# A change to a kernel

A Trainium2 kernel in raw Bass. Each change is traced through the code before it is run; then its result is given, and at the end why.

## The inputs

From the reference program:

~~~python
D_MODEL = 1024
BATCH = 1
SEQ = 512
DEPTH = 1
HEAD_DIM = 64
NSA_HEADS = 8
NSA_KV_GROUPS = 2
SWA_HEADS = 8
SWA_KV_GROUPS = 2
FOX_HEADS = 8
MIX_WIDTH = 8 * HEAD_DIM
N_BRANCH = 3
Q_BLOCK = 128
CMP_LEN = 32
CMP_STRIDE = 16
CMP_HIDDEN = 256
SLC_LEN = 64
SLC_TOPK = 8
NSA_WINDOW = 256
SWA_WINDOW = 128
N_BUCKETS = 32
MAX_DISTANCE = 128
D_FF = 256 * ((8 * D_MODEL // 3 + 255) // 256)
CONV_WIDTH = 3
RMS_EPS = 1e-6
NEG_INF = -1e30
FORCE_SCORE = 1e9
N_QK_GAINS = 6
KV_A = NSA_KV_GROUPS * HEAD_DIM
KV_B = SWA_KV_GROUPS * HEAD_DIM
IN_SPLITS = (
    ('a_q', NSA_HEADS * HEAD_DIM), ('a_kc', KV_A), ('a_vc', KV_A), ('a_ks', KV_A), ('a_vs', KV_A),
    ('a_kw', KV_A), ('a_vw', KV_A), ('a_gate', NSA_HEADS * 3),
    ('b_q', SWA_HEADS * HEAD_DIM), ('b_k', KV_B), ('b_v', KV_B),
    ('c_q', FOX_HEADS * HEAD_DIM), ('c_k', FOX_HEADS * HEAD_DIM), ('c_v', FOX_HEADS * HEAD_DIM),
    ('c_f', FOX_HEADS),
    ('merge', N_BRANCH * D_MODEL),
)
DEPTH_2 = 2
def setup_inputs(seed=0):
    out = dict(first_inputs(seed))
    for name, value in second_inputs(seed + 1).items():
        if name != "x":
            out[name + "_2"] = value
    return out
def setup_inputs(seed=0):
    import zlib
    import numpy as np
    out = dict(_drawn_inputs(seed))
    spreads = {}
    factors = {'qk_gain': 2.922,
     'sinks': 7.727,
     'conv_b': 3.78,
     'b_ada_2': 2.752,
     'q_scale_2': 8.0,
     'k_scale_2': 8.0,
     'sgu_ln_g_2': 25.069,
     'sgu_ln_b_2': 25.059,
     'b_spatial_2': 25.528,
     'w_branch_a_2': 3.224}
    for name, (base, spread) in spreads.items():
        noise = np.random.default_rng([zlib.crc32(name.encode()), seed]).standard_normal(out[name].shape)
        drawn = base * np.exp(spread * noise) if base else spread * noise
        out[name] = jnp.asarray(drawn.astype(out[name].dtype))
    for name, factor in factors.items():
        out[name] = (out[name] * factor).astype(out[name].dtype)
    return out
~~~

## The kernel

This version passes the check below. Parts that the changes do not touch are left out, as marked.

~~~python
from contextlib import ExitStack
import numpy as np
import concourse.bass as bass
from concourse import mybir
F32 = mybir.dt.float32
R32 = mybir.dt.float32r
ACT = mybir.ActivationFunctionType
ALU = mybir.AluOpType
AX = mybir.AxisListType
P = 128
T = 512
TT = T // P
D = 1024
DK = D // P
# ... lines 15 to 21 left out
N_CMP = 31
CMP_HID = 256
L_TAB = 384
LAYERS = 2
# ... lines 26 to 29 left out
SHIFT1, SCALE1, GATE1, SHIFT2, SCALE2, GATE2 = [i * DK for i in range(6)]
# ... lines 31 to 34 left out
AT_ONES = 2 * MAX_NORMED - 2
# ... lines 36 to 41 left out
def shape_constants():
# ... lines 43 to 45 left out
    block = ((p // HD) == (c // HD)).astype(np.float32)
# ... lines 47 to 77 left out
    before = (np.arange(P)[:, None] < np.arange(P)[None, :]).astype(np.float32)
# ... lines 79 to 87 left out
    for first in (0, 32):
# ... lines 89 to 97 left out
def vectors_by_partition(given):
# ... lines 99 to 106 left out
    first = [twice(given["qk_gain"][0]), turned(given["norm_mix"][0]), turned(given["norm_ffn"][0])]
# ... lines 108 to 117 left out
class Chain:
    def __init__(self, sem, eng):
        self.sem, self.n, self.eng = sem, 0, eng
    def __call__(self, ins):
        ins.then_inc(self.sem, 1)
        self.n += 1
# ... lines 124 to 177 stand in the diff
        self.issued = 0
        total = [0] * self.slots
        self.need = []
        for c, parts in enumerate(chunks):
            total[c % self.slots] += 16 * len(parts)
            self.need.append(total[c % self.slots])
    def slot(self, c, k, n, at=0):
        return self.mem[:, c % self.slots, at:at + k * n].rearrange("p (k n) -> p k n", k=k)
    def run_ahead(self, sp, end):
        for c in range(self.issued, min(end + self.slots, len(self.chunks))):
            if c >= self.slots:
                sp.wait_ge(self.used, c - self.slots + 1)
            for at, k, n, part, src in self.chunks[c]:
                sp.dma_start(self.slot(c, k, n, at)[part], src).then_inc(self.loaded[c % self.slots], 16)
# ... lines 192 to 200 stand in the diff
    def __init__(self, prog, ctx, ring, pieces):
        self.ring, self.pieces = ring, pieces
        self.hi = prog.sb(ctx, "pieces_hi", [P, self.BUFFERS, 4, P], R32)
        self.lo = prog.sb(ctx, "pieces_lo", [P, self.BUFFERS, 4, P], R32)
# ... lines 205 to 213 left out
    def rest(self, dve, s, i):
# ... lines 215 to 218 left out
        if leaves:
            dve.wait_ge(s["lo_ready"], i + 1)
            dve.sem_inc(self.ring.used, 1)
# ... lines 222 to 229 left out
class Modulation:
    def __init__(self, prog, ctx, cond, first, end, buffers):
        self.buffers = buffers
        self.prog, self.cond, self.first, self.end = prog, cond, first, end
        self.views = [rows(prog.dram["w_ada_2"][j // ADA])[:, :, j % ADA * 512:(j % ADA + 1) * 512] for j in range(first, end)]
# ... lines 235 to 243 stand in the diff
        while 4 * self.n_loads < self.all_rows and 4 * (self.n_loads - self.buffers + 1) <= done:
            i = self.n_loads
            if i >= self.buffers:
                act.wait_ge(self.row, 4 * (i - self.buffers + 1))
            part = i % 2 * 4
            act.dma_start(self.mem[:, i % self.buffers, :, :],
                          self.views[i // 2][:, part:part + 4, :]).then_inc(self.loaded[i % self.buffers], 16)
            self.n_loads += 1
    def add_rows(self, dve, n):
        for r in range(self.n_rows, min(self.n_rows + n, self.all_rows)):
            j, k, i = r // DK, r % DK, r // 4
            if r % 4 == 0:
                dve.wait_ge(self.loaded[i % self.buffers], 16 * (i // self.buffers + 1))
            if k == 0 and j >= 2:
                dve.wait_ge(self.summed, j - 1)
            if k > 0:
                dve.wait_ge(self.row, r)
            w, acc, c = self.mem[:, i % self.buffers, r % 4, :], self.acc[:, j % 2, :], self.cond[:, k:k + 1]
            if k == 0:
                dve.tensor_scalar(acc, w, c, None, ALU.mult).then_inc(self.row, 1)
            else:
                dve.scalar_tensor_tensor(out=acc, in0=w, scalar=c, in1=acc, op0=ALU.mult, op1=ALU.add).then_inc(self.row, 1)
        self.n_rows = min(self.n_rows + n, self.all_rows)
    def sum_columns(self, pe, done):
        while self.n_sums < min(done, self.all_rows) // DK:
            j = self.n_sums
            pe.wait_ge(self.row, DK * (j + 1))
# ... lines 271 to 273 left out
            last.then_inc(self.summed, 1)
            self.n_sums += 1
    def finish(self, prog, mod, small):
        cols = slice(4 * self.first, 4 * self.end)
        with prog.stage("biased") as (block, s):
            @block.tensor
            def _(pe):
                self.sum_columns(pe, self.all_rows)
            @block.vector
            def _(dve):
                dve.wait_ge(self.summed, self.end - self.first)
                dve.tensor_tensor(mod[:, cols], self.bank[:, :], small[:, cols], ALU.add).then_inc(s["biased"], 1)
                if self.end == ADA * LAYERS:
                    dve.wait_ge(s["biased"], 1)
                    for l in range(LAYERS):
# ... lines 289 to 299 stand in the diff
    return w.rearrange("(k p) n -> p k n", p=P)
ALL, LEFT, RIGHT = slice(0, P), slice(0, HD), slice(HD, P)
class Heads:
    def __init__(self, tiles, normed, turned):
# ... lines 304 to 307 left out
        for n, (j, x, gain) in enumerate(normed):
            self.at_square.setdefault(2 * j + 3, []).append(n)
            self.at_sum.setdefault(2 * j + 4, []).append(n)
# ... lines 311 to 317 left out
def project_heads(prog, ring, tiles, h, end, normed, turned, tables=(), forget=None, sinks=None):
# ... lines 319 to 321 left out
    with ExitStack() as ctx:
# ... lines 323 to 341 left out
        with side as (block, s):
            @block.sync
            def _(sp):
                for table in made:
                    table.load(sp, s)
                if forget:
                    forget.load(sp, s)
                if sinks is not None:
                    sp.dma_start(sinks[:, 0, :], d["sinks"].to_broadcast([P, H])).then_inc(s["sinks_loaded"], 16)
                first = tiles[0][0]
                for i, table in enumerate(made):
                    ring.run_ahead(sp, first + i + 1)
                    table.write(sp, s)
                ring.run_ahead(sp, end)
            if forget:
                @block.gpsimd
                def _(pool):
                    forget.clear_rows(pool, s)
            @block.tensor
            def _(pe):
                def wait_emptied(j):
                    pe.wait_ge(s["emptied_dve"] if j % 2 == 0 else s["emptied_act"], j // 2 + 1)
                def sum_squares(n):
                    pe.wait_ge(s["squared"], n + 1)
                    first = AT_ONES - 2 * n
# ... lines 367 to 401 left out
            def _(act):
# ... lines 403 to 407 left out
                def square(n):
                    j, x, gain = normed[n]
# ... lines 410 to 479 left out
    def __init__(self, prog, ctx, line, tables, group, reach, order):
        self.prog, self.tables, self.group, self.order = prog, tables, group, order
        self.width = tables.shape[2]
        self.first = 1 + (H + 2) * order
        self.tab = prog.sb(ctx, f"tab_{order}", [33, H])
        self.hot = prog.sb(ctx, f"hot_{order}", [33, L_TAB])
        self.line = line
# ... lines 487 to 528 left out
    def __init__(self, prog, ctx, f, left, right):
        self.prog, self.f, self.left, self.right = prog, f, left, right
        self.fb = prog.sb(ctx, "fb", [H, 1])
        self.work = prog.sb(ctx, "work", [H, 3, T])
        self.minus = prog.sb(ctx, "minus", [P, T])
# ... lines 534 to 554 left out
        work, left, right, minus, prog = self.work, self.left, self.right, self.minus, self.prog
# ... lines 556 to 582 left out
def attention(prog, units, oT, loads=()):
# ... lines 584 to 587 left out
        summed = prog.ps(ctx, "summed", [P, 2, T])
# ... lines 589 to 600 left out
                def _(sp):
                    for dst, view in loads:
                        sp.dma_start(dst, view).then_inc(s["side_loaded"], 16)
                    sp.wait_ge(s["side_loaded"], 16 * len(loads))
# ... lines 605 to 699 left out
                        dve.tensor_scalar(probs, probs, a, x["factor"], ALU.mult, ALU.mult).then_inc(s["scaled"], 1)
# ... lines 701 to 715 left out
    return dict(q=q, k=k, n=n, v=v, tile=tile, opens=opens, closes=closes, bias=bias, extra=extra, sink=sink,
                minus_sink=minus_sink, factor=factor, first=first, last=last)
# ... lines 718 to 737 left out
    for which in range(2):
# ... lines 739 to 751 left out
    for part in range(2):
# ... lines 753 to 758 left out
def opening(prog, ring, params, x_tok, square, gather, xT, x_loaded, gain, heads_gains, query_scales, cond, h):
    nc, d = prog.nc, prog.dram
    hi, lo = h
    with ExitStack() as ctx:
# ... lines 763 to 768 left out
        with prog.stage(*[f"x_loaded_{t}" for t in range(TT)], "params_loaded", "square_loaded", "gather_loaded", "filled",
# ... lines 770 to 772 left out
            def _(sp):
                sp.dma_start(params[:, :], d["vectors"]).then_inc(s["params_loaded"], 16)
                for t in range(TT):
                    sp.dma_start(x_tok[:, t, :], d["x"][0, t * P:(t + 1) * P, :]).then_inc(s[f"x_loaded_{t}"], 16)
                sp.dma_start(square[:, :], d["cst_square"]).then_inc(s["square_loaded"], 16)
                sp.dma_start(gather[:, :], d["cst_norm"][:, 0:AT_SELECT]).then_inc(s["gather_loaded"], 16)
                sp.dma_start(select[:, :], d["cst_norm"][0:N_ROWS, AT_SELECT:NORM_W]).then_inc(s["gather_loaded"], 16)
                ring.run_ahead(sp, 0)
                sp.dma_start(xT[:, :, :], d["x_turned"]).then_inc(x_loaded, 16)
                sp.wait_ge(s["gather_loaded"], 32)
            @block.gpsimd
            def _(pool):
                pool.memset(prog.eps[:, :], RMS_EPS).then_inc(s["filled"], 1)
                pool.memset(prog.ones[:, :], 1.0)
                pool.memset(prog.ln_eps[:, :], LN_EPS)
                pool.memset(prog.zeros[:, :], 0.0)
                pool.wait_ge(s["gather_loaded"], 32)
                pool.tensor_copy(prog.select[:, :], select[:, :])
            @block.tensor
            def _(pe):
                pe.wait_ge(s["square_loaded"], 16)
                for m in range(DK):
                    side = m // 4
                    pe.wait_ge(s["scaled_dve"], 2 * side + 2)
                    pe.wait_ge(s["scaled_act"], 2 * side + 2)
                    for t in range(TT):
                        last = pe.transpose(banks[:, m, t * P:(t + 1) * P], x_hat[:, t, m * P:(m + 1) * P], prog.ident[:, :])
                    last.then_inc(s["turned"], 1)
            @block.scalar
            def _(act):
# ... lines 803 to 817 left out
                for m in range(DK):
                    act.wait_ge(s["turned"], m + 1)
                    act.activation(hi[:, m, :], banks[:, m, :], ACT.Copy, scale=gain[:, m:m + 1]).then_inc(s["hi_ready"], 1)
            @block.vector
            def _(dve):
# ... lines 823 to 834 left out
                for m in range(DK):
                    dve.wait_ge(s["hi_ready"], m + 1)
                    dve.scalar_tensor_tensor(out=lo[:, m, :], in0=banks[:, m, :], scalar=gain[:, m:m + 1],
                                             in1=hi[:, m, :].bitcast(F32), op0=ALU.mult, op1=ALU.subtract)
def first_block(prog, xT, mod, params, square):
    nc, d = prog.nc, prog.dram
# ... lines 841 to 844 left out
    with ExitStack() as ctx:
# ... lines 846 to 852 stand in the diff
        conv_w = small[:, at_taps:at_taps + 3 * FT].rearrange("p (i f) -> p i f", i=3)
# ... lines 854 to 856 left out
        with ExitStack() as mixers:
            oT = prog.sb(mixers, "oT", [P, 3, 4, T])
            heads = mixers.enter_context(ExitStack())
# ... lines 860 to 871 left out
            heads.close()
            with ExitStack() as merged:
# ... lines 874 to 876 left out
                residual_product(prog, ring, at["w_out"], y, xT, ada=ada, x_loaded=x_loaded,
                                 norm=(oT[:, 2, 0:3, :], norm_ffn, ffn_sums, *h))
                ada.finish(prog, mod, ada_small)
        with ExitStack() as ffn:
            spread = prog.sb(ffn, "spread", [P, T])
            ada = Modulation(prog, ffn, cond, ADA_MERGE, ADA * LAYERS, 3)
# ... lines 883 to 893 stand in the diff
    return [(chunk, w[:, :, start + i * P:start + (i + 1) * P], [(ALL, WHOLE, dst[:, i, :])])
            for i in range(dst.shape[1])]
def twin_tiles(ring, chunk, stride, start, dst, shifted=False):
    w = ring.slot(chunk, DK, stride)
    parts = []
    for g in range(2):
        parts.append((half(g), WHOLE, dst[LEFT, g, :]))
        if shifted:
            parts.append((half(g), slice(1, T), dst[RIGHT, g, 0:T - 1]))
        else:
            parts.append((half(g), WHOLE, dst[RIGHT, g, :]))
    return [(chunk, w[:, :, start:start + P], parts)]
def mixer_a(prog, ring, at, h, oT, gains, pos, tables_b):
    nc, d = prog.nc, prog.dram
    with ExitStack() as ctx:
# ... lines 909 to 935 left out
        for m in range(H // 2):
            for t in range(TT):
                tile = (m, slice(t * P, (t + 1) * P))
                for branch in range(3):
                    for h in (2 * m, 2 * m + 1):
# ... lines 941 to 957 left out
                        else:
                            n = 7 + 8 * t
                            first = 415 - P * t
                            units.append(unit(query, kcT[side, g, 0:n], n, [(n, vc[0:n, g, :])], tile,
                                              bias=tables[:, h, first:first + 16 * (n - 1) + 1:16],
                                              factor=factors[:, h:h + 1] if t == 0 else gate, **ends))
        attention(prog, units, oT[:, 0, :, :])
def compress(prog, ring, at, cT, kcT, vc, pos, gain, tables, near, w_tok, factors):
    nc, d = prog.nc, prog.dram
    with ExitStack() as ctx:
        w2 = prog.sb(ctx, "w2", [P, 2, 2, HD])
        window = prog.sb(ctx, "window", [P, 2, 16, 2 * N_CMP])
        hid = prog.sb(ctx, "hid", [P, 2, 2, 2 * N_CMP])
# ... lines 971 to 981 left out
        with prog.stage("loaded", "window_ready", "hidden_ready", "gelu_made", "hidden_turned", "gelu_ready", "keys_made", "out_ready", "keys_ready",
                        "squared", "summed", "root_ready", "rstd_ready", "spread_ready") as (block, s):
            @block.sync
            def _(sp):
                for which in range(2):
                    sp.dma_start(w2[:, which, :, :], rows(d["cmp_w2"][0, which], 2)).then_inc(s["loaded"], 16)
                ring.run_ahead(sp, at["cmp_w1"] + 2)
            @block.tensor
            def _(pe):
# ... lines 991 to 1018 left out
                first = AT_ONES
# ... lines 1020 to 1132 left out
def merge_branches(prog, ring, c0, h, oT, y, n_branch, ada=None):
# ... lines 1134 to 1155 left out
            def _(sp):
                ring.run_ahead(sp, c0 + n)
# ... lines 1158 to 1248 left out
def residual_product(prog, ring, c0, y, xT, factor=None, ada=None, x_loaded=None, norm=None):
# ... lines 1250 to 1262 left out
            def _(sp):
                ring.run_ahead(sp, c0 + 2)
            if norm:
                @block.gpsimd
                def _(pool):
                    pool.wait_ge(s["squared"], 1)
                    for m in range(1, DK - 1):
                        pool.wait_ge(s["squared"], m + 1)
                        if m >= 2:
                            pool.wait_ge(s["gathered"], m - 1)
                        pool.tensor_tensor(squares[:, 2, :], squares[:, 2, :], squares[:, m % 2, :],
                                           ALU.add).then_inc(s["gathered"], 1)
# ... lines 1275 to 1376 left out
                def _(sp):
                    ring.run_ahead(sp, c0 + (FH + 1) // 2)
                @block.gpsimd
                def _(pool):
                    if opens:
                        pool.wait_ge(s["spread_ready"], 1)
                    for m in range(FH):
                        pool.wait_ge(s["gelu_ready"], m + 1)
                        pool.tensor_tensor(taps[:, m % 2, :], taps[:, m % 2, :], spread[:, :],
                                           ALU.mult).then_inc(s["scaled"], 1)
# ... lines 1387 to 1497 left out
            banks = prog.ps(down, "down", [P, 4, T])
# ... lines 1499 to 1508 left out
                def _(sp):
                    ring.run_ahead(sp, c1 + DK // 2)
                @block.tensor
                def _(pe):
                    for m in range(DK):
                        if m >= 4:
                            pe.wait_ge(s["added"], m - 3)
                        for j, k in enumerate(starts):
                            split.product(pe, s, n * m + j, banks[:, m % 4, :], hid_hi, hid_lo, k, j == 0, j == n - 1)
                        ada.sum_columns(pe, ada_down + ADA_D * (m - 1))
                @block.scalar
                def _(act):
                    for i in range(n * DK):
                        if i % n == 0:
                            ada.load(act, ada_down + ADA_D * (i // n - 1))
                        split.round(act, s, i)
                @block.vector
                def _(dve):
                    def add(m):
                        dve.wait_ge(s["piece_used"], n * (m + 1))
                        dve.tensor_tensor(xT[:, m, :], banks[:, m % 4, :], xT[:, m, :], ALU.add).then_inc(s["added"], 1)
                    for m in range(DK):
                        for j in range(n):
                            split.rest(dve, s, n * m + j)
                        if m >= 1:
                            add(m - 1)
                        ada.add_rows(dve, ADA_D)
                    add(DK - 1)
# ... lines 1537 to 1540 left out
EXPERTS, TOP, GROUPS, TOP_GROUPS = 64, 8, 8, 4
FF = 256
# ... lines 1543 to 1574 left out
class Experts:
    WHOLE, FIRST, SECOND = range(3)
    def __init__(self, prog, ctx, l):
# ... lines 1578 to 1585 stand in the diff
        return self.mem[:, slot, 0:4 * DK * P].rearrange("p (h k n) -> p h k n", h=2, k=DK)
    def down(self, slot):
# ... lines 1588 to 1593 left out
    def load_up(self, sp, slot, e):
        for m in range(2):
            at = 2 * m * DK * P
            sp.dma_start(self.mem[:, slot, at:at + 2 * DK * P],
                         self.routed[m][self.l, e].rearrange("(p k) n -> p (k n)", p=P)).then_inc(self.up_loaded[slot], 16)
# ... lines 1599 to 1607 stand in the diff
        self.halves = (LEFT, RIGHT)
        self.seats = prog.sb(ctx, "seats", [P, 2, TT, P], R32)
        self.picked = prog.sb(ctx, "picked", [P, TT, 2, 4], R32)
# ... lines 1611 to 1617 stand in the diff
        if b == 1:
            for i, e in enumerate(es):
                dve.tensor_copy(self.picked[:, :, i:i + 1, :], info[:, :, bass.ds(e, 1), :])
        for t in range(TT):
            for i, e in enumerate(es):
                part = self.parts(b)[i]
                last = dve.tensor_scalar(self.seats[:, b, t, part], prog.count[:, 0:part.stop - part.start], firsts[i],
# ... lines 1625 to 1636 left out
    def keep_reads(self, dve, b, out):
        for i, part in enumerate(self.parts(b)):
            last = dve.tensor_scalar(self.read_at[part, b:b + 1], out[part, 4 * i:4 * i + 1], float(T), None, ALU.add)
        return last
    def keep_notes(self, dve, b, j, out):
        for i, part in enumerate(self.parts(b)):
            last = dve.tensor_copy(self.note[part, bass.ds(j, 1), :].rearrange("p a n -> p (a n)"),
                                   out[part, 4 * i + 1:4 * i + 4])
        return last
    def gather(self, prog, pool, b, last_token):
        return pool.indirect_dma_start(self.x[:, b, :], None, prog.dram["tokens"],
# ... lines 1648 to 1656 stand in the diff
    n_rows = N_ROWS
    with ExitStack() as ctx:
# ... lines 1659 to 1690 left out
        with prog.stage(*Split.SEMS, "gather_loaded", "select_ready", "rope_loaded", "tables", "affine_loaded", "h_made", "h_rounded", "h_split", "emptied_dve",
# ... lines 1692 to 1695 left out
            def _(sp):
                ring.run_ahead(sp, 0)
                sp.dma_start(prog.gather[:, :], d["cst_norm"][:, 0:AT_SELECT]).then_inc(s["gather_loaded"], 16)
                sp.dma_start(select[:, :], d["cst_norm"][0:N_ROWS, AT_SELECT:SELECT_2]).then_inc(s["gather_loaded"], 16)
                sp.dma_start(rope[:, :], d["cst_rope"]).then_inc(s["rope_loaded"], 16)
                for i, name in enumerate(("sgu_ln_g_2", "sgu_ln_b_2")):
                    sp.dma_start(affine[:, i, :], d[name][l:l + 1, :].to_broadcast([P, SGU])).then_inc(s["affine_loaded"], 16)
                for dst, src in tables:
                    sp.dma_start(dst, src).then_inc(s["tables"], 16)
                ring.run_ahead(sp, u + 1)
                if tables:
                    sp.wait_ge(s["tables"], 16 * len(tables))
            @block.gpsimd
            def _(pool):
                pool.memset(prog.zeros[:, :], 0.0)
                pool.wait_ge(s["gather_loaded"], 32)
                pool.tensor_copy(prog.select[:, :], select[:, :]).then_inc(s["select_ready"], 1)
            @block.tensor
            def _(pe):
                def sum_squares(n):
                    pe.wait_ge(s["squared"], n + 1)
                    first = AT_ONES - 2 * n
# ... lines 1718 to 1924 left out
            def _(pe):
                for m in range(4):
                    for g in (2 * m, 2 * m + 1):
                        ps = half(g)
                        for t in range(TT):
                            last = pe.matmul(banks[ps, m, t * P:(t + 1) * P], v[:, t, g * HD:(g + 1) * HD],
                                             w_sT[:, g, :], start=True, stop=True)
                    last.then_inc(s["mixed_ready"], 1)
            @block.vector
            def _(dve):
                link = Chain(s["step"], dve)
                for m in range(4):
                    dve.wait_ge(s["mixed_ready"], m + 1)
                    for_each = b_wide[:, m:m + 1, :].to_broadcast([P, TT, P])
                    link(dve.tensor_tensor(work[:, m % 2, :].rearrange("p (t i) -> p t i", t=TT),
                                           banks[:, m, :].rearrange("p (t i) -> p t i", t=TT), for_each, ALU.add))
                    link(dve.tensor_tensor(oT[:, m, :], oT[:, m, :], work[:, m % 2, :], ALU.mult))
def route_tokens(prog, experts, passes, late_norms, mod, xT, rw, rb, shared_down, shared_down_loaded,
                 hid, sel, seat, info, plan, base):
    nc, d = prog.nc, prog.dram
    gain, shift = late_norms[:, 0, :], late_norms[:, 1, :]
    with ExitStack() as ctx:
# ... lines 1947 to 1976 left out
        before, index = prog.before, prog.index
# ... lines 1978 to 1985 left out
        with prog.stage("shared_loaded", "folded", "rows_turned", "stats_ready", "moments_ready", "root_ready", "rstd_ready",
# ... lines 1987 to 1993 stand in the diff
                        for at in ((0,) if b == 0 else (P, P + 1))]
            @block.gpsimd
            def _(pool):
                pool.memset(passes.x[:, :, :], 0.0).then_inc(s["cleared"], 1)
                last_token = pool.to_reg(T - 1)
                pool.wait_ge(s["cleared"], 1)
                pool.wait_ge(s["stored"], 16)
                for b in range(2):
                    pool.wait_ge(s["read_noted"], b + 1)
                    pool.sem_inc(s["go"], 1)
                    passes.gather(prog, pool, b, last_token).then_inc(passes.gathered[b], 16)
            @block.sync
            def _(sp):
                for j in range(2):
                    sp.dma_start(shared_up[:, j, :, :], rows(experts.shared[j])).then_inc(s["shared_loaded"], 16)
                sp.dma_start(shared_down[:, :, :], rows(experts.shared[2], 2)).then_inc(shared_down_loaded, 16)
                sp.wait_ge(s["h_copied"], 2 * TT)
                sp.dma_start(d["tokens"].rearrange("(t p) n -> p t n", p=P), h_tok[:, :, :]).then_inc(s["stored"], 16)
                sp.wait_ge(s["plan_ready"], 1)
                experts.first_loads(sp, plan)
                sp.wait_ge(s["stored"], 16)
# ... lines 2015 to 2121 left out
            def _(dve):
# ... lines 2123 to 2256 left out
                for i, (own, other) in enumerate((((1, 0), (0, 0)), ((0, 1), (1, 1)))):
                    first = firsts[:, 1 - i:2 - i]
# ... lines 2259 to 2282 left out
                for b in range(2):
                    dve.wait_ge(s["found"], b + 1)
                    passes.keep_reads(dve, b, find_ps[b]).then_inc(s["read_noted"], 1)
                    passes.keep_notes(dve, b, b, find_ps[b]).then_inc(s["noted"], 1)
                shared_hidden(0)
                shared_hidden(1)
def routed_experts(prog, experts, passes, seat, info, plan, base):
    nc, d = prog.nc, prog.dram
    with ExitStack() as ctx:
        note, x, gathered, halves = passes.note, passes.x, passes.gathered, passes.halves
        share = prog.sb(ctx, "share", [P, P])
        write_at = ctx.enter_context(nc.sbuf_tensor(f"write_at_{prog.stages}", [P, 2], mybir.dt.uint32))
        xT = prog.sb(ctx, "x_turned", [P, 2, DK, P])
        gated = prog.sb(ctx, "gated", [P, 2, FF])
        hid = prog.sb(ctx, "hid_seats", [P, 2, FF])
# ... lines 2298 to 2301 left out
        up_ps = prog.ps(ctx, "up_ps", [P, 2, T])
        hid_ps = prog.ps(ctx, "hid_ps", [P, T])
# ... lines 2304 to 2312 stand in the diff
            def end_of(eng):
                return eng.value_load(plan[0:1, 2 * P:2 * P + 1], min_val=15, max_val=31)
            def past(j, n):
                return not isinstance(j, int) or j >= n
            def all_waited(eng, sems, n):
                for sem in sems:
                    eng.wait_ge(sem, n)
# ... lines 2320 to 2357 left out
                    pool.sem_inc(s["go"], 1)
# ... lines 2359 to 2364 left out
                    pool.sem_inc(s["go"], 1)
# ... lines 2366 to 2389 left out
            def _(pe):
# ... lines 2391 to 2407 left out
                def up(r, b):
# ... lines 2409 to 2429 left out
                def down(r, b):
# ... lines 2431 to 2530 left out
            def _(dve):
# ... lines 2532 to 2561 left out
                def weigh(r, b):
# ... lines 2563 to 2571 left out
                    dve.wait_ge(s["shared_out"], j + 1)
                    dve.tensor_scalar(y[:, b, 0:512], y_ps[:, 0, :], share[:, bass.ds(j, 1)], None,
                                      ALU.mult).then_inc(s["y_dve"], 1)
                for sem in (s["matched"], s["read_noted"], s["noted"]):
                    dve.sem_inc(sem, 2)
# ... lines 2577 to 2602 left out
                with dve.Fori(2, last) as r:
                    both(r)
# ... lines 2605 to 2611 stand in the diff
    with ExitStack() as ctx:
        rows_sb = prog.sb(ctx, "rows_sb", [P, 2 * TT, half_r, D])
# ... lines 2614 to 2618 left out
        if out is not None:
# ... lines 2620 to 2622 left out
        with prog.stage(*[f"loaded_{j}" for j in range(2 * TT)], "halved", "paired", "turned", "updated", "rows_made",
# ... lines 2624 to 2631 left out
            def _(sp):
                for j in range(2 * TT):
                    t, part = j // 2, j % 2
                    sp.dma_start(rows_sb[:, j, :, :],
                                 results[t, :, part * half_r:(part + 1) * half_r, :]).then_inc(s[f"loaded_{j}"], 16)
                    if out is not None and j == 1:
                        for i in range(2):
                            sp.dma_start(norm_rows[:, i, :], rows_of_norm[i].to_broadcast([P, D])).then_inc(
# ... lines 2640 to 2699 left out
            def _(act):
                for t in range(TT):
# ... lines 2702 to 2711 left out
                    if out is None:
                        for m in range(DK if t < TT - 1 else 4):
                            if m % 4 == 0:
                                act.wait_ge(s["backed"], 2 * t + m // 4 + 1)
                            act.activation(xT[:, m, tile(t)], banks[:, 6 + m // 4, (m % 4) * P:(m % 4 + 1) * P],
                                           ACT.Identity, bias=shift[:, m:m + 1],
                                           scale=gain[:, m:m + 1]).then_inc(s["applied"], 1)
            def finish_rows(eng, t, scaled, finished, n):
                eng.wait_ge(s["normalised"], 2 * t + 2)
                eng.tensor_tensor(done_rows[:, t, :], rows_hat[:, t % 2, :], norm_rows[:, 0, :],
                                  ALU.mult).then_inc(s[scaled], 1)
# ... lines 2723 to 2731 stand in the diff
            @block.vector
            def _(dve):
# ... lines 2734 to 2740 left out
                def update(t):
                    for m in range(DK):
                        if m % 4 == 0:
                            dve.wait_ge(s["turned"], DK * (2 * t + 1) + m + 4)
                        dve.scalar_tensor_tensor(out=xT[:, m, tile(t)], in0=sums(t, m), scalar=factor[:, m:m + 1],
                                                 in1=xT[:, m, tile(t)], op0=ALU.mult, op1=ALU.add).then_inc(s["updated"], 1)
# ... lines 2747 to 2779 left out
def second_block(prog, xT, all_mod, late, out):
    nc, d = prog.nc, prog.dram
    with ExitStack() as ctx:
# ... lines 2783 to 2785 left out
        prog.before, prog.count, prog.index, prog.limits, prog.steps, prog.behind, prog.absent, prog.turns = [
            lists[:, sum(LISTS[0:i]):sum(LISTS[0:i + 1])] for i in range(len(LISTS))]
# ... lines 2788 to 2791 left out
        for l in range(LAYERS):
            mod = all_mod[:, 6 * DK * l:6 * DK * (l + 1)]
            small = late[:, 32 + l * SMALL:32 + (l + 1) * SMALL]
            norms = small[:, 0:4 * DK].rearrange("p (i k) -> p i k", i=4)
            qk = small[:, 4 * DK:4 * DK + 2]
            with ExitStack() as mixer:
# ... lines 2798 to 2801 left out
                with ExitStack() as heads:
# ... lines 2803 to 2810 left out
                    token_inputs(prog, ring, at, l, xT, mod, h, qk, tables if l == 0 else [], qT, kT, v_tok,
# ... lines 2812 to 2815 left out
                                   [(w_sT[:, :, :], d["gating_weights"][l]), (b_wide[:, :, :], d["gating_shifts"][l])])
                    spatial_gating(prog, w_sT, b_wide, v, oT[:, 1, :, :])
# ... lines 2818 to 2831 stand in the diff
                info = prog.sb(moe, "info", [P, TT, EXPERTS, 4], R32)
                base = prog.sb(moe, "base", [P, 2, P])
                plan = moe.enter_context(nc.sbuf_tensor(f"plan_{prog.stages}", [1, 2 * P + 1], mybir.dt.int32))
                passes = Passes(prog, moe)
# ... lines 2836 to 2856 stand in the diff
    dram["tokens"] = nc.dram_tensor("tokens", [T, D], F32, kind="Internal").ap()
    dram["results"] = nc.dram_tensor("results", [T * TOP, D], F32, kind="Internal").ap()
    with ExitStack() as ctx:
        square = prog.sb(ctx, "square", [P, CST_W])
        prog.ones = prog.sb(ctx, "ones", [P, P])
        prog.eps = prog.sb(ctx, "eps", [P, 1])
        prog.ln_eps = prog.sb(ctx, "ln_eps", [P, 1])
        prog.ident = square[:, IDENT:IDENT + P]
        prog.block_ones = square[:, BLOCK:BLOCK + P]
        prog.window = square[:, WIN:WIN + P]
        prog.causal = square[:, CAUSAL:CAUSAL + T]
        prog.seen = square[:, SEEN:SEEN + 1]
        prog.fox = square[:, FOXSEL:FOXSEL + H]
        xT = prog.sb(ctx, "xT", [P, DK, T])
        mod = prog.sb(ctx, "all_mod", [P, 6 * DK * LAYERS])
# ... lines 2872 to 2880 left out
def kernel(**inputs):
# ... lines 2882 to 2884 left out
    arrays, dram = {}, {}
# ... lines 2886 to 2891 left out
    for name, a in given.items():
        arrays[f"in_{name}_dram"] = a
        dram[name] = nc.dram_tensor(f"in_{name}_dram", a.shape, mybir.dt.from_np(a.dtype), kind="ExternalInput").ap()
# ... lines 2895 to 2897 left out
~~~

## The check

Each version is built for the chip and then run in the instruction-level simulator with its race detector on. The run must end, and the outputs must be finite and agree with the reference within bounds. A version can fail by a data race, a semaphore race, a deadlock, NaN or inf, wrong values, a read of memory that it has not written, or a refusal by the build. The simulator fills memory that was never written with NaN and refuses most reads of bytes that still belong to an earlier tile.

## Change 1, to the kernel above

~~~diff
--- before.py
+++ after.py
@@ -124,54 +124,63 @@
         self.eng.wait_ge(self.sem, self.n)
 class Program:
     def __init__(self, nc, dram):
-        self.nc, self.dram, self.previous, self.stages = nc, dram, None, 0
+        self.nc, self.dram, self.stages = nc, dram, 0
+        self.retired = []
     def sb(self, ctx, name, shape, dtype=F32):
         return ctx.enter_context(self.nc.sbuf_tensor(f"{name}_{self.stages}", shape, dtype))
     def ps(self, ctx, name, shape):
         return ctx.enter_context(self.nc.psum_tensor(f"{name}_{self.stages}", shape, F32))
-    def stage(self, *names, pool_dma=()):
-        return Stage(self, names, pool_dma)
+    def stage(self, *names, drains=True):
+        return Stage(self, names, drains)
+    def semaphores(self, names):
+        holder = ExitStack()
+        return holder, [holder.enter_context(self.nc.semaphore(f"{name}_{self.stages}")) for name in names]
+    def retire(self, holder, sems):
+        self.retired.append((holder, sems))
     def finish(self):
-        with Stage(self, (), ()):
+        with Stage(self, (), True):
             pass
-        self.previous = None
+        self.close_retired()
+    def close_retired(self):
+        for holder, sems in self.retired:
+            holder.close()
+        self.retired = []
+def runs_of(numbers):
+    out = []
+    for n in sorted(numbers):
+        if out and out[-1].stop == n:
+            out[-1] = range(out[-1].start, n + 1)
+        else:
+            out.append(range(n, n + 1))
+    return out
 class Stage:
-    def __init__(self, prog, names, pool_dma):
-        self.prog, self.names, self.pool_dma = prog, names + pool_dma, pool_dma
+    def __init__(self, prog, names, drains):
+        self.prog, self.names, self.drains = prog, names, drains
     def __enter__(self):
-        nc = self.prog.nc
-        self.holder = ExitStack()
-        self.prog.stages += 1
-        self.sems = [self.holder.enter_context(nc.semaphore(f"{n}_{self.prog.stages}")) for n in self.names]
-        self.block = nc.Block()
-        block = self.block.__enter__()
-        before = self.prog.previous
-        if before is not None and before.sems:
-            @block.sync
-            def _(sp):
-                for name, sem in zip(before.names, before.sems):
-                    if name not in before.pool_dma:
-                        sp.sem_clear(sem)
-        if before is not None and before.pool_dma:
-            @block.gpsimd
-            def _(pool):
-                for name, sem in zip(before.names, before.sems):
-                    if name in before.pool_dma:
-                        pool.dma_reset(range(sem.num, sem.num + 1))
-                        pool.sem_clear(sem)
-        return block, dict(zip(self.names, self.sems))
+        prog = self.prog
+        prog.stages += 1
+        self.holder, self.sems = prog.semaphores(self.names)
+        self.block = prog.nc.Block(no_gpsimd_drain=not self.drains)
+        return self.block.__enter__(), dict(zip(self.names, self.sems))
     def __exit__(self, *exc):
-        self.block.__exit__(*exc)
+        prog, block = self.prog, self.block
         if exc[0] is None:
-            if self.prog.previous is not None:
-                self.prog.previous.holder.close()
-            self.prog.previous = self
+            gone = [sem.num for holder, sems in prog.retired for sem in sems]
+            if gone:
+                @block.sync
+                def _(sp):
+                    for run in runs_of(gone):
+                        sp.sem_clear(run)
+        block.__exit__(*exc)
+        if exc[0] is None:
+            prog.close_retired()
+            prog.retire(self.holder, self.sems)
 class Ring:
     def __init__(self, prog, ctx, chunks, slots, size):
         self.nc, self.chunks, self.slots = prog.nc, chunks, slots
         self.mem = prog.sb(ctx, "weights", [P, slots, size])
-        self.loaded = [ctx.enter_context(prog.nc.semaphore(f"weights_loaded_{i}")) for i in range(slots)]
-        self.used = ctx.enter_context(prog.nc.semaphore("weights_used"))
+        self.holder, sems = prog.semaphores([f"weights_loaded_{i}" for i in range(slots)] + ["weights_used"])
+        self.loaded, self.used = sems[0:slots], sems[slots]
         self.plan()
     def plan(self):
         chunks = self.chunks
@@ -192,9 +201,8 @@
         self.issued = max(self.issued, min(end + self.slots, len(self.chunks)))
     def wait(self, eng, c):
         eng.wait_ge(self.loaded[c % self.slots], self.need[c])
-    def clear(self, sp):
-        for sem in self.loaded + [self.used]:
-            sp.sem_clear(sem)
+    def retire(self, prog):
+        prog.retire(self.holder, self.loaded + [self.used])
 class Split:
     SEMS = ("hi_ready", "lo_ready", "piece_used")
     BUFFERS = 3
@@ -235,9 +243,9 @@
         self.mem = prog.sb(ctx, "ada_weights", [P, self.buffers, 4, 512])
         self.acc = prog.sb(ctx, "ada_acc", [P, 2, 512])
         self.bank = prog.ps(ctx, "ada_sums", [P, 4 * (end - first)])
-        self.loaded = [ctx.enter_context(prog.nc.semaphore(f"ada_loaded_{first}_{i}")) for i in range(self.buffers)]
-        self.row = ctx.enter_context(prog.nc.semaphore(f"ada_row_{first}"))
-        self.summed = ctx.enter_context(prog.nc.semaphore(f"ada_summed_{first}"))
+        self.holder, sems = prog.semaphores([f"ada_loaded_{first}_{i}" for i in range(buffers)] +
+                                            [f"ada_row_{first}", f"ada_summed_{first}"])
+        self.loaded, (self.row, self.summed) = sems[0:buffers], sems[buffers:]
         self.all_rows = DK * (end - first)
         self.n_loads = self.n_rows = self.n_sums = 0
     def load(self, act, done):
@@ -289,11 +297,7 @@
                         for scale in (SCALE1, SCALE2):
                             part = mod[:, 6 * DK * l + scale:6 * DK * l + scale + DK]
                             dve.tensor_scalar(part, part, 1.0, None, ALU.add)
-        with prog.stage("none") as (block, s):
-            @block.sync
-            def _(sp):
-                for sem in self.loaded + [self.row, self.summed]:
-                    sp.sem_clear(sem)
+        prog.retire(self.holder, self.loaded + [self.row, self.summed])
 def split_pair(prog, ctx):
     return [prog.sb(ctx, name, [P, DK, T], R32) for name in ("h_hi", "h_lo")]
 def rows(w, k=DK):
@@ -846,7 +850,7 @@
         pos = late[:, 0:32].rearrange("p (w l) -> p w l", w=2)
         cond = ada_small[:, 6 * DK * LAYERS:6 * DK * LAYERS + DK]
         ring = Ring(prog, ctx, chunks, 3, 32 * P)
-        x_loaded = ctx.enter_context(nc.semaphore("x_turned_loaded"))
+        x_holder, (x_loaded,) = prog.semaphores(["x_turned_loaded"])
         at_norm, at_taps = 6, 6 + 2 * DK
         gains = small[:, 0:6]
         norm_mix, norm_ffn = small[:, at_norm:at_norm + DK], small[:, at_norm + DK:at_taps]
@@ -883,11 +887,8 @@
             for part in range(2):
                 conv_ffn(prog, ring, at, part, h, xT, conv_w, conv_b, ada, ffn_sums, spread)
             ada.finish(prog, mod, ada_small)
-        with prog.stage("none") as (block, s):
-            @block.sync
-            def _(sp):
-                ring.clear(sp)
-                sp.sem_clear(x_loaded)
+        ring.retire(prog)
+        prog.retire(x_holder, [x_loaded])
 WHOLE = slice(0, T)
 def feature_tiles(ring, chunk, stride, start, dst):
     w = ring.slot(chunk, DK, stride)
@@ -1578,8 +1579,8 @@
         d = prog.dram
         self.l = l
         self.mem = prog.sb(ctx, "experts", [P, 3, EXPERT])
-        self.up_loaded = [ctx.enter_context(prog.nc.semaphore(f"up_loaded_{i}")) for i in range(3)]
-        self.down_loaded = [ctx.enter_context(prog.nc.semaphore(f"down_loaded_{i}")) for i in range(3)]
+        self.holder, sems = prog.semaphores([f"{part}_loaded_{i}" for part in ("up", "down") for i in range(3)])
+        self.up_loaded, self.down_loaded = sems[0:3], sems[3:6]
         self.shared = [d["ws_gate_2"][l], d["ws_up_2"][l], d["ws_down_2"][l]]
         self.routed = [d["w_gate_2"], d["w_up_2"], d["w_down_2"]]
     def up(self, slot):
@@ -1599,9 +1600,8 @@
     def load_down(self, sp, slot, e):
         sp.dma_start(self.mem[:, slot, 4 * DK * P:6 * DK * P],
                      self.routed[2][self.l, e].rearrange("(p k) n -> p (k n)", p=P)).then_inc(self.down_loaded[slot], 16)
-    def clear(self, sp):
-        for sem in self.up_loaded + self.down_loaded:
-            sp.sem_clear(sem)
+    def retire(self, prog):
+        prog.retire(self.holder, self.up_loaded + self.down_loaded)
 class Passes:
     def __init__(self, prog, ctx):
         nc = prog.nc
@@ -1611,7 +1611,8 @@
         self.note = prog.sb(ctx, "note", [P, P, 3])
         self.read_at = ctx.enter_context(nc.sbuf_tensor(f"read_at_{prog.stages}", [P, 2], mybir.dt.uint32))
         self.x = prog.sb(ctx, "x_seats", [P, 2, D])
-        self.gathered = [ctx.enter_context(nc.semaphore(f"gathered_{b}")) for b in range(2)]
+        self.holder, sems = prog.semaphores(["gathered_0", "gathered_1", "scattered_0", "scattered_1"])
+        self.gathered, self.scattered = sems[0:2], sems[2:4]
     def parts(self, b):
         return (ALL,) if b == 0 else self.halves
     def select(self, prog, dve, b, es, firsts, seat, info):
@@ -1648,9 +1649,9 @@
                                        bass.IndirectOffsetOnAxis(ap=self.read_at[:, b:b + 1], axis=0),
                                        bounds_check=last_token, oob_is_err=False)
     def clear(self, pool):
-        for sem in self.gathered:
-            pool.dma_reset(range(sem.num, sem.num + 1))
-            pool.sem_clear(sem)
+        for run in runs_of([sem.num for sem in self.gathered + self.scattered]):
+            pool.dma_reset(run)
+            pool.sem_clear(run)
 def token_inputs(prog, ring, at, l, xT, mod, h, qk, tables, qT, kT, v_tok, zT, uT, v):
     nc, d = prog.nc, prog.dram
     h_hi, h_lo = h
@@ -1987,7 +1988,7 @@
                         "offset_ready", "normalised_act", "normalised_dve", "early", "back_made", "x_made", "h_made", "made", "made_copied", "made_turned", "scored", "step", "h_turned",
                         "h_copied", "stored", "gate_made", "up_made", "silu_ready", "chosen", "counted", "cols_ready",
                         "plan_turned", "plan_ready", "cleared", "matched", "found", "noted",
-                        "read_noted", "go") as (block, s):
+                        "read_noted", "go", drains=False) as (block, s):
             find_ps = [banks[:, 1 + b, 0:8] for b in range(2)]
             def experts_of(eng, b):
                 return [eng.value_load(plan[0:1, at:at + 1], min_val=0, max_val=EXPERTS - 1)
@@ -2304,9 +2305,8 @@
         y_ps = prog.ps(ctx, "y_ps", [P, 2, T])
         with prog.stage("matched", "found", "noted", "read_noted", "turned", "copied_dve", "copied_act",
                         "up_made_0", "up_made_1", "up_made_2", "silu_ready", "hid_ready", "hid_turned", "hid_copied",
-                        "down_made_0", "down_made_1", "down_made_2", "write_noted", "y_dve", "y_act", "go", "shared_out",
-                        pool_dma=("scattered_0", "scattered_1")) as (block, s):
-            scattered = (s["scattered_0"], s["scattered_1"])
+                        "down_made_0", "down_made_1", "down_made_2", "write_noted", "y_dve", "y_act", "go", "shared_out", drains=False) as (block, s):
+            scattered = passes.scattered
             up_made = ((s["up_made_0"],), (s["up_made_1"], s["up_made_2"]))
             down_made = ((s["down_made_0"],), (s["down_made_1"], s["down_made_2"]))
             whole, first, second = experts.WHOLE, experts.FIRST, experts.SECOND
@@ -2605,7 +2605,7 @@
                 product(last, 0)
                 weigh(end, 1)
                 weigh(last, 0)
-def combine(prog, shared_down, hid, shared_loaded, xT, factor, gain, shift, rows_of_norm, out):
+def combine(prog, passes, shared_down, hid, shared_loaded, xT, factor, gain, shift, rows_of_norm, out):
     nc, d = prog.nc, prog.dram
     results = d["results"].rearrange("(t p r) n -> t p r n", p=P, r=TOP)
     half_r = TOP // 2
@@ -2723,9 +2723,10 @@
                 eng.wait_ge(s[scaled], n)
                 eng.tensor_tensor(done_rows[:, t, :], done_rows[:, t, :], norm_rows[:, 1, :],
                                   ALU.add).then_inc(s[finished], 1)
-            if out is not None:
-                @block.gpsimd
-                def _(pool):
+            @block.gpsimd
+            def _(pool):
+                passes.clear(pool)
+                if out is not None:
                     pool.wait_ge(s["norm_loaded"], 32)
                     for t in range(TT - 1):
                         finish_rows(pool, t, "scaled", "finished", t + 1)
@@ -2818,14 +2819,11 @@
                 y = [prog.sb(mixer, name, [P, DK, T], R32) for name in ("y_hi", "y_lo")]
                 merge_branches(prog, ring, at["merge"], h, oT, y, 2)
                 residual_product(prog, ring, at["w_out"], y, xT, mod[:, GATE1:GATE1 + DK])
-                with prog.stage("none") as (block, s):
-                    @block.sync
-                    def _(sp):
-                        ring.clear(sp)
+                ring.retire(prog)
             with ExitStack() as summed, ExitStack() as moe:
                 shared_down = prog.sb(summed, "shared_down", [P, 2, D])
                 hid = prog.sb(summed, "hid_shared", [P, 2, T])
-                shared_loaded = summed.enter_context(nc.semaphore("shared_down_loaded"))
+                shared_holder, (shared_loaded,) = prog.semaphores(["shared_down_loaded"])
                 experts = Experts(prog, moe, l)
                 sel = prog.sb(moe, "chosen", [P, TT, EXPERTS])
                 seat = prog.sb(moe, "seat", [P, TT, EXPERTS])
@@ -2836,21 +2834,13 @@
                 route_tokens(prog, experts, passes, norms, mod, xT, router[:, l, :, :], rb[:, l, :], shared_down, shared_loaded,
                              hid, sel, seat, info, plan, base)
                 routed_experts(prog, experts, passes, seat, info, plan, base)
-                with prog.stage("none") as (block, s):
-                    @block.sync
-                    def _(sp):
-                        experts.clear(sp)
-                    @block.gpsimd
-                    def _(pool):
-                        passes.clear(pool)
+                experts.retire(prog)
                 moe.close()
-                combine(prog, shared_down, hid, shared_loaded, xT, mod[:, GATE2:GATE2 + DK], norms[:, 2, :],
+                combine(prog, passes, shared_down, hid, shared_loaded, xT, mod[:, GATE2:GATE2 + DK], norms[:, 2, :],
                         norms[:, 3, :], [d["ln2_g_2"][l:l + 1, :], d["ln2_b_2"][l:l + 1, :]],
                         out if l == LAYERS - 1 else None)
-                with prog.stage("none") as (block, s):
-                    @block.sync
-                    def _(sp):
-                        sp.sem_clear(shared_loaded)
+                passes.holder.close()
+                prog.retire(shared_holder, [shared_loaded])
 def build(nc, dram, out):
     prog = Program(nc, dram)
     dram["scratch"] = nc.dram_tensor("scratch", [H, P * L_TAB], F32, kind="Internal").ap()
~~~

### Trace

**Step 1. Inventory, in diff order.**
- `Program`: `previous` becomes a list `retired`; `semaphores`, `retire`, `close_retired`, `runs_of` are added.
- `Stage`: clears move from the head of the next block to its tail, on sync, by ranges. `drains=False` gives `no_gpsimd_drain=True`.
- `Ring`, `Modulation`, `Experts`, `Passes`, `x_loaded`, `shared_loaded`: semaphores come from `prog.semaphores`. All but those of `Passes` are retired instead of cleared in a "none" stage.
- `scattered_0/1` move from the stage to `Passes`.
- `route_tokens` and `routed_experts` lose the GpSimd drain.
- `combine` takes `passes` and clears four semaphores on Pool in both layers.
- The "none" stages disappear.

**Step 2. Life of a stage's semaphores.** Take stages N and N+1. At exit of N, `prog.retire(self.holder, self.sems)` runs after `block.__exit__`. Stage N+1 allocates its own while N's holder is open, so the numbers are disjoint. At exit of N+1, `gone` holds N's numbers, sync clears them, the block closes, and `close_retired()` frees them. Stage N+2 can reuse a number only after that block end. Can a wait of N see the clear? N's block end lies between them. Can N+1's own semaphores be in `gone`? They are appended after the clear is built, so no.

**Step 3. `runs_of`.** For numbers 7, 8, 9, 12: range(7,8), then stop 8 equals 8 gives range(7,9), then range(7,10), and 12 starts range(12,13). A live semaphore between two retired ones is never covered. Is a range legal for `sem_clear`? The old code passed a range to `dma_reset` and a handle to `sem_clear`. The builder's signature is not printed, so this remains a small build risk on both sync and Pool.

**Step 4. Two sync bodies in one block.** The old code registered a clear on `block.sync` before the user's body. The new one registers after it. In `route_tokens` the tail clear names the preceding `residual_product` stage and the ring. No instruction of the routing stage waits on those, so position within the block is free.

**Step 5. Ring.** `sems[0:slots]` with 3 slots gives three loaded semaphores, and `sems[slots]` is `weights_used`. `ring.retire(prog)` comes after the last stage that uses the ring. Could a prefetch be in flight? `run_ahead` stops at `min(end + self.slots, len(self.chunks))`, so it loads only listed chunks. `ring.run_ahead(sp, c1 + DK // 2)` in the last product runs to the tail, and consumers wait `need[c]` through `wait`. The removed block carried only clears and held no wait on those loads.

**Step 6. Modulation.** For `buffers` = 3 there are five names; `sems[3:]` unpacks to `row` and `summed`. In `finish`, `retire` follows the "biased" stage. The second `Modulation` is created before the next stage, when the first's numbers are not yet cleared. Could it receive dirty numbers? The first holder is still open in `retired`, so it cannot. The final `tensor_scalar` additions have no increment; they finish at the "biased" block's end, whose Vector handling is untouched, since only GpSimd draining has a switch.

**Step 7. Names when the counter advances less.** Tiles and semaphores carry `prog.stages`. With residual's stage at S, `experts_S`, `x_seats_S`, `gathered_0_S` and `shared_down_loaded_S` are made now at S instead of S+1. Residual's stage has `gathered_S`, which differs from `gathered_0_S`. Residual's tiles were named at S-1. `routed_experts` makes `share`, `gated` and the rest at S+1; `combine` makes `rows_sb` at S+2, distinct from those. The ring of the next layer comes after `combine`'s increment. No printed pair collides.

**Step 8. Count of semaphores.** The routing stage has about 42 names; the expert stage has 22, plus six for experts, four for passes and one shared. With the retired routing set the sum is about 75, under 256 with ample room. In the routing stage the retired ring adds five.

**Step 9. No drain after `route_tokens`.** Pool's work is `pool.memset(passes.x...)`, then `pool.wait_ge(s["cleared"], 1)`, so the memset has landed. Then come sequencer waits, `sem_inc(s["go"], 1)` and two gathers incrementing `passes.gathered[b]`. The gathers may cross the block end. What protects `x` and `read_at`? The semaphore survives, as it did before, and consumers in the expert stage must wait on it; `gathered` is read there from `passes`. Their waits are in left-out lines. `go` is cleared only at the expert block's tail, a block later.

**Step 10. No drain after `routed_experts`.** Scatters write `results` and read `y` and `write_at`. `combine` loads `results` at once on sync and reuses SBUF after `moe.close()`. The Trainium skill's page on DMA says queue order does not order a dependent DMA; only the full completion count does. So a final wait on `scattered` is required. `all_waited(eng, sems, n)` exists for such waits, but Pool's tail (2366 to 2389) is left out. The old version also needed these increments finished before `dma_reset` and `sem_clear` in its following stage, though a Pool drain stood between. Whether that drain covered DMA is not shown, so no failure can be derived.

**Step 11. Clear in `combine`.** `passes.clear(pool)` is Pool's first work, on four numbers grouped in runs. Every wait on them belongs to the two earlier blocks. Does Pool still join the block end? The flag names only the drain, so that reading leaves the clear after the other engines' waits. In layer 0 the body ends there; in layer 1 it continues with `pool.wait_ge(s["norm_loaded"], 32)`, another number. `passes.holder.close()` comes after `combine`, so reuse follows its end. Layer 1 starts from zero with a fresh set.

**Step 12. `scattered` as a list.** Indexing and iteration work as with the tuple. `passes.clear` concatenates it, `self.gathered + self.scattered`, and both are lists. Its starting value is zero, since nothing increments it in routing.

**Step 13. End of kernel.** `finish` opens an empty Stage whose tail clears the last `combine` set and `shared_loaded`. Its own holder is empty, and `close_retired()` closes it. A later start finds zeros. `x_holder` is cleared in the second block's first stage.

**Step 14. Weighing.** No fault follows from a printed line. The riskiest new access is `combine`'s load of `results` and its clear of `scattered` with no Pool drain before them; a final scatter wait in the unseen tail must close it. If absent, a race would be the first failure. Range clears are the second risk. The clearing order itself closes with `block.__exit__(*exc)` standing before `close_retired()`. The forecast is a pass.

Verdict before the run: it passes the check (chance of passing: 75 in 100).

### Result

The version passed the check. It also gave the right result on a Trainium2 chip.

## Why change 1 passed

A near version failed with a data race:

~~~text
RaceCondition: Single-core race (core 0)
READ(zeros_0) without proper synchronization with prior op WRITE(zeros_0) which is Pool instruction #8, but this READ is only synchronized with Pool instructions through #5.
Prior Instruction I-70 :  PL Memset out=[dt.float32@zeros_0_set:[[512, 128], [1, 512]]] mode=Const constant=0 
Current Instruction I-680 : ACT Activation wait:S[line_ready_0_2]>=1 out=[dt.float32@oT_0_set+2048:[[6144, 128], [1, 256]]] in=[dt.float32@zeros_0_set:[[512, 128], [1, 256]], dt.float32@line_1_set:[[3072, 128], [1, 1]], 1, 0] func=ActivationFunctionType.Identity  update:S[edge_ready_0_2]++1
~~~

From that version to this one:

~~~diff
--- before.py
+++ after.py
@@ -131,6 +131,6 @@
     def ps(self, ctx, name, shape):
         return ctx.enter_context(self.nc.psum_tensor(f"{name}_{self.stages}", shape, F32))
-    def stage(self, *names):
-        return Stage(self, names)
+    def stage(self, *names, drains=True):
+        return Stage(self, names, drains)
     def semaphores(self, names):
         holder = ExitStack()
@@ -139,5 +139,5 @@
         self.retired.append((holder, sems))
     def finish(self):
-        with Stage(self, (), drains=True):
+        with Stage(self, (), True):
             pass
         self.close_retired()
@@ -155,5 +155,5 @@
     return out
 class Stage:
-    def __init__(self, prog, names, drains=False):
+    def __init__(self, prog, names, drains):
         self.prog, self.names, self.drains = prog, names, drains
     def __enter__(self):
@@ -1989,5 +1989,5 @@
                         "h_copied", "stored", "gate_made", "up_made", "silu_ready", "chosen", "counted", "cols_ready",
                         "plan_turned", "plan_ready", "cleared", "matched", "found", "noted",
-                        "read_noted", "go") as (block, s):
+                        "read_noted", "go", drains=False) as (block, s):
             find_ps = [banks[:, 1 + b, 0:8] for b in range(2)]
             def experts_of(eng, b):
@@ -2306,5 +2306,5 @@
         with prog.stage("matched", "found", "noted", "read_noted", "turned", "copied_dve", "copied_act",
                         "up_made_0", "up_made_1", "up_made_2", "silu_ready", "hid_ready", "hid_turned", "hid_copied",
-                        "down_made_0", "down_made_1", "down_made_2", "write_noted", "y_dve", "y_act", "go", "shared_out") as (block, s):
+                        "down_made_0", "down_made_1", "down_made_2", "write_noted", "y_dve", "y_act", "go", "shared_out", drains=False) as (block, s):
             scattered = passes.scattered
             up_made = ((s["up_made_0"],), (s["up_made_1"], s["up_made_2"]))
~~~

The place that could most easily break is Pool work that carries no increment and is read in a later block. In `opening`, `pool.memset(prog.zeros[:, :], 0.0)` has none. The block's closing GpSimd drain is what orders it before later readers. This version keeps that drain there through `def stage(self, *names, drains=True)` and `no_gpsimd_drain=not self.drains`.

The near version had `drains=False` as the default of `Stage`, so every stage but the one in `finish` lost its Pool drain. Its message names the result: I-70, the Memset of `zeros_0` and Pool instruction #8, is read by Activation I-680, which is ordered with Pool only through #5. The differing lines restore the drain everywhere except in `route_tokens` and `routed_experts`.

In `route_tokens` the only Pool compute printed is `pool.memset(passes.x[:, :, :], 0.0).then_inc(s["cleared"], 1)`, followed by `pool.wait_ge(s["cleared"], 1)`, so it needs no drain. The Pool body of `routed_experts` is mostly left out; the passing run is the evidence for it.

The deciding rule is that a Pool write read in a later block needs a semaphore or a drain. The message shows it, and the Trainium skill's PSUM page says a drain waits for the engine to go fully idle. The near version on the chip: not run.

The trace in hindsight. Step 9 decided most: it found the memset of `x` waited on before the undrained end. No step asked which uncounted Pool writes, such as `zeros` in `opening`, still rely on the kept drains.

Step 8's counts of names and of their sum are false. "about 42 names": the routing stage lists 36. "the sum is about 75": 36 + 22 + 6 + 4 + 1 is 69, still under 256.

Steps 9 and 10 rested on left-out lines, for the waits on `gathered` and `scattered`. Step 3 left open whether `sem_clear` takes a range; the build accepted it. The simulator pass reports no race on `results`, and the chip run gave the right result. Step 11's reading that Pool still joins the block end fits the pass but is not shown directly.

To carry over. When a change drops the GpSimd drain at a block's end, list every Pool read and write in that block that no waited increment covers, and find the accesses in later blocks that read or overwrite what it wrote or overwrite what it read; drop the drain only where none remains.
